# A change to a kernel

A Trainium2 kernel in raw Bass. Each change is traced through the code before it is run; then its result is given, and at the end why.

## The inputs

From the reference program:

~~~python
D_MODEL = 1024
BATCH = 1
SEQ = 128
DEPTH = 2
DEC_BATCH = 1
DEC_SEQ = 512
PAST_LEN = 128
GRID_W = 64
ROPE_BASE = 10000.0
NORM_EPS = 1e-6
Q_BLOCK = 128
F_GROUPS = 4
F_CH = 64
D_FOURIER = F_GROUPS * F_CH
DIFF_HEADS = 4
DIFF_DH = 64
D_DIFF = DIFF_HEADS * 2 * DIFF_DH
MLA_HEADS = 4
MLA_Q_RANK = 256
MLA_KV_RANK = 128
MLA_NOPE = 64
MLA_ROPE = 32
MLA_V = 64
D_MLA = MLA_HEADS * MLA_V
D_MIX = D_FOURIER + D_DIFF + D_MLA
IN_SPLITS = (D_FOURIER, D_DIFF, D_DIFF, D_DIFF, MLA_Q_RANK, MLA_KV_RANK, MLA_ROPE)
IN_COLS = sum(IN_SPLITS)
IN_OFFSETS = tuple(int(o) for o in np.cumsum(IN_SPLITS)[:-1])
N_EXPERTS = 16
EC_CAPACITY_FACTOR = 2
EXPERT_FF = 1024
N_MOD = 6
kernel_name = 'hybrid_fourier_diffattn_mla_ec_dit_step'
_drawn_inputs = setup_inputs
def setup_inputs(seed: int = 0) -> dict:
    key = jax.random.key(seed)
    ks = jax.random.split(key, 26)
    f32 = jnp.float32
    nrm = lambda k, shape, s=1.0: (jax.random.normal(k, shape, f32) * s)
    return {
        'x_prompt': nrm(ks[0], (BATCH, SEQ, D_MODEL)),
        'x_sample': nrm(ks[1], (DEC_BATCH, DEC_SEQ, D_MODEL)),
        'cache_diff_k': nrm(ks[2], (DEC_BATCH, DEPTH, PAST_LEN, DIFF_HEADS, 2 * DIFF_DH)),
        'cache_diff_v': nrm(ks[3], (DEC_BATCH, DEPTH, PAST_LEN, DIFF_HEADS, 2 * DIFF_DH)),
        'cache_mla_ckv': nrm(ks[4], (DEC_BATCH, DEPTH, PAST_LEN, MLA_KV_RANK)),
        'cache_mla_kpe': nrm(ks[5], (DEC_BATCH, DEPTH, PAST_LEN, MLA_ROPE)),
        'c': nrm(ks[6], (DEC_BATCH, D_MODEL)),
        'c_ctx': nrm(ks[7], (D_MODEL,)),
        'w_ada': nrm(ks[8], (DEPTH, D_MODEL, N_MOD * D_MODEL), 0.5 * D_MODEL ** -0.5),
        'b_ada': nrm(ks[9], (DEPTH, N_MOD * D_MODEL), 0.02),
        'g_attn': 1.0 + nrm(ks[10], (DEPTH, D_MODEL), 0.1),
        'g_ffn': 1.0 + nrm(ks[11], (DEPTH, D_MODEL), 0.1),
        'w_in': nrm(ks[12], (DEPTH, D_MODEL, IN_COLS), D_MODEL ** -0.5),
        'w_four': nrm(ks[13], (DEPTH, F_GROUPS, F_CH, F_CH), F_CH ** -0.5),
        'diff_lambda': nrm(ks[14], (DEPTH, 4, DIFF_DH), 0.1),
        'g_subln': 1.0 + nrm(ks[15], (DEPTH, 2 * DIFF_DH), 0.1),
        'g_mla_q': 1.0 + nrm(ks[16], (DEPTH, MLA_Q_RANK), 0.1),
        'w_mla_uq': nrm(ks[17], (DEPTH, MLA_Q_RANK, MLA_HEADS * (MLA_NOPE + MLA_ROPE)), MLA_Q_RANK ** -0.5),
        'g_mla_kv': 1.0 + nrm(ks[18], (DEPTH, MLA_KV_RANK), 0.1),
        'w_mla_ukv': nrm(ks[19], (DEPTH, MLA_KV_RANK, MLA_HEADS * (MLA_NOPE + MLA_V)), MLA_KV_RANK ** -0.5),
        'w_out': nrm(ks[20], (DEPTH, D_MIX, D_MODEL), D_MIX ** -0.5),
        'w_router': nrm(ks[21], (DEPTH, D_MODEL, N_EXPERTS), D_MODEL ** -0.5),
        'w_e_gate': nrm(ks[22], (DEPTH, N_EXPERTS, D_MODEL, EXPERT_FF), D_MODEL ** -0.5),
        'w_e_up': nrm(ks[23], (DEPTH, N_EXPERTS, D_MODEL, EXPERT_FF), D_MODEL ** -0.5),
        'w_e_down': nrm(ks[24], (DEPTH, N_EXPERTS, EXPERT_FF, D_MODEL), EXPERT_FF ** -0.5),
        'g_final': 1.0 + nrm(ks[25], (D_MODEL,), 0.1),
    }
def setup_inputs(seed=0):
    import zlib
    import numpy as np
    out = dict(_drawn_inputs(seed))
    spreads = {}
    factors = {'cache_mla_ckv': 7.161, 'cache_mla_kpe': 8.0, 'g_subln': 2.681, 'g_mla_q': 8.0}
    for name, (base, spread) in spreads.items():
        noise = np.random.default_rng([zlib.crc32(name.encode()), seed]).standard_normal(out[name].shape)
        drawn = base * np.exp(spread * noise) if base else spread * noise
        out[name] = jnp.asarray(drawn.astype(out[name].dtype))
    for name, factor in factors.items():
        out[name] = (out[name] * factor).astype(out[name].dtype)
    return out
~~~

## The kernel

This version passes the check below. Parts that the changes do not touch are left out, as marked.

~~~python
from contextlib import ExitStack
import numpy as np
import concourse.bass as bass
from concourse import mybir
F32 = mybir.dt.float32
F32R = mybir.dt.float32r
ALU = mybir.AluOpType
ACT = mybir.ActivationFunctionType
AX = mybir.AxisListType
P = 128
D = 1024
KD = D // P
DEPTH = 2
CTX, LAT, PAST = 128, 512, 128
TOK = CTX + LAT
NB = TOK // P
KEYS = LAT + PAST
GRID_W = 64
ROPE_BASE = 10000.0
EPS = 1e-6
HEADS = 4
DH = 64
NOPE, ROPE, VDIM = 64, 32, 64
QM = NOPE + ROPE
F_CH = 64
E_N = 16
PAIRS = E_N // 2
CAP = 2 * LAT // E_N
CAPX = 2 * CTX // E_N
SLOT_TOK = CAP + CAPX
# ... lines 31 to 35 left out
RING = 4
# ... lines 37 to 42 left out
K_ID, K_ROTD, K_ROTM = 0, 128, 256
K_ROPED = K_ROTM + QM
K_ROPEM = K_ROPED + 2 * LAT
K_CHAN = K_ROPEM + 2 * LAT
K_SEQX = K_CHAN + 2 * P
K_IOTA = K_SEQX + 2 * CTX
K_SLOT = K_IOTA + CAP
K_SLOTX = K_SLOT + 1
# ... lines 51 to 53 left out
GATE, UP, DOWN = range(3)
# ... lines 55 to 60 stand in the diff
UNITS = 22
# ... lines 62 to 68 stand in the diff
        self.sem, self.per, self.setup, self.step = sem, per, setup, step
    def at(self, turn, k):
        return turn * (self.per * self.step) + (self.setup + k) * self.step
def build(nc, a):
    ctx = ExitStack()
    with ctx:
        def sb(name, shape):
            return ctx.enter_context(nc.sbuf_tensor(name, shape, F32))
        def signal(name, per, setup=0, step=1):
            return Signal(ctx.enter_context(nc.semaphore(name)), per, setup, step)
        def reused(first, *later):
            for name, shape, dt in (first, *later):
                with nc.sbuf_tensor(name, shape, dt) as t:
                    yield t
        xT = sb("xT", [P, KD, TOK])
# ... lines 84 to 90 stand in the diff
        mod = sb("mod", [P, N_MOD * KD, 2])
        gain = sb("gain", [P, 2, KD, 2])
        condT = sb("condT", [P, 3 * KD])
        condP = sb("condP", [P, KD, 32])
        wuq = sb("wuq", [P, 2, HEADS * QM])
        wukv = sb("wukv", [P, HEADS * (NOPE + VDIM)])
        wfour = sb("wfour", [P, 2, P])
        wrt = sb("wrt", [P, KD, E_N])
        dlam = sb("dlam", [P, 4, DH])
        lamt = sb("lamt", [P, 2])
        lamw = sb("lamw", [P, 4])
        gsub = sb("gsub", [P, 1])
        cache_k = sb("cache_k", [P, HEADS * P])
        cache_v = sb("cache_v", [P, HEADS * P])
        cache_ckv = sb("cache_ckv", [P, P])
        cache_kpe = sb("cache_kpe", [P, QM])
        chanw = sb("chanw", [P, 2, 2, P])
        k_rows = sb("k_rows", [P, HEADS * P])
# ... lines 109 to 112 left out
        lg = sb("lg", [P, NB, E_N])
        lmax = sb("lmax", [P, NB])
# ... lines 115 to 129 stand in the diff
            n = int(np.prod(dims))
            v = arena[:, at:at + n]
            if len(dims) == 2:
                v = v.rearrange("p (a b) -> p a b", a=dims[0])
            if len(dims) == 3:
                v = v.rearrange("p (a b c) -> p a b c", a=dims[0], b=dims[1])
            return v
# ... lines 137 to 150 left out
        dprod = region(15008, 2, DH)
        yT = hT
# ... lines 153 to 164 stand in the diff
        cond_rows = region(0, P)[0:3 * KD, :]
        cond_e = region(P, P)[0:2 * KD, :]
        x_rows = hT[:, :, :].rearrange("p a b -> p (a b)").rearrange("p (b d) -> p b d", b=NB)
        ident = consts[:, K_ID:K_ID + P]
# ... lines 169 to 174 left out
        S = [ctx.enter_context(nc.psum_tensor(f"S{i}", [P, 1024], F32)) for i in range(2)]
        T = ctx.enter_context(nc.psum_tensor("T", [P, 1024], F32))
        U = ctx.enter_context(nc.psum_tensor("U", [P, 1024], F32))
        lat_bank = [T[:, 0:512], T[:, 512:1024]]
        ctx_bank = [U[:, 0:512], U[:, 512:1024]]
# ... lines 180 to 185 left out
        xt_ps, xt_sb = signal("xt_ps", 0, KD), signal("xt_sb", 0, KD)
# ... lines 187 to 193 stand in the diff
        gain_sb = signal("gain_sb", 1)
# ... lines 195 to 210 left out
        lam_prod, lam_exp, lam_done = signal("lam_prod", 1), signal("lam_exp", 1), signal("lam_done", 1)
# ... lines 212 to 216 left out
        lg_ps, lg_shift, lg_exp, aff_rows = (signal(n, 1) for n in ("lg_ps", "lg_shift", "lg_exp", "aff_rows"))
        aff_ps, pos_done, pr_ps = (signal(n, 1) for n in ("aff_ps", "pos_done", "pr_ps"))
        pr_sb = signal("pr_sb", 1, 1)
        hr_ps, hr_v, hr_a = signal("hr_ps", NB), signal("hr_v", NB), signal("hr_a", NB)
# ... lines 221 to 234 stand in the diff
        step_v = ctx.enter_context(nc.semaphore("step_v"))
# ... lines 236 to 238 left out
        def _(sp):
            sp.dma_start(consts[:, :], a["consts"]).then_inc(const_in.sem, 16)
            sp.dma_start(cond_rows[0:KD, :], a["c_ctx"].rearrange("(k p) -> k p", p=P)).then_inc(const_in.sem, 16)
            sp.dma_start(cond_rows[KD:2 * KD, :], a["c"].rearrange("b (k p) -> (b k) p", p=P)).then_inc(const_in.sem, 16)
            sp.dma_start(cond_rows[2 * KD:3 * KD, :], a["g_final"].rearrange("(k p) -> k p", p=P)).then_inc(const_in.sem, 16)
            sp.dma_start(x_rows[:, 0, :], a["x_prompt"].rearrange("b n d -> (b n) d")).then_inc(x_in.sem, 16)
# ... lines 245 to 273 stand in the diff
                        sp.wait_ge(done.sem, value)
                    rows = src.rearrange("(k p) n -> p k n", p=P)
                    n = rows.shape[2]
                    sp.dma_start(ring[:, i % RING, :, 0:n], rows).then_inc(slot_in[i % RING].sem, 16)
# ... lines 278 to 284 left out
                def pair_read(t, j):
# ... lines 286 to 293 stand in the diff
                load(CH_V, a["w_in"][l, :, C_V:C_CQ], dense_read(CH_MLA))
# ... lines 295 to 298 left out
                def expert_piece(pair, j):
                    later, j = divmod(j, PAIR_CHUNKS)
                    i, matrix, half = GROUPS_OF_PAIR[j]
# ... lines 302 to 333 left out
        def _(pe):
            pe.wait_ge(const_in.sem, const_in.at(0, 0))
# ... lines 336 to 341 stand in the diff
                for b in range(NB):
                    dst = ctx_bank[k % 2][:, 0:P] if b == 0 else lat_bank[k % 2][:, (b - 1) * P:b * P]
# ... lines 344 to 360 left out
            def wide_norm(l, which):
                for k in range(KD):
                    pe.wait_ge(sq_done.sem, sq_done.at(l, which * KD + k + 1))
                    flags = dict(start=(k == 0), stop=(k == KD - 1))
                    pe.matmul(sum_lat, ones[:, :], scr[:, k % 2, CTX:TOK], **flags)
# ... lines 366 to 372 stand in the diff
                    pe.wait_ge(adar_sb.sem, adar_sb.at(l, c + 1))
# ... lines 374 to 398 left out
                def turn_pairs(r, rows, unit):
                    pe.wait_ge(unit_lat.sem, unit_lat.at(l, unit + 1))
                    if r >= 1:
                        pe.wait_ge(rope_sb.sem, rope_sb.at(l, r))
# ... lines 403 to 408 stand in the diff
                    lat, cx = unit_banks(u)
# ... lines 410 to 636 left out
                def turn_lat(u):
                    pe.wait_ge(xg_rows.sem, xg_rows.at(u, 1))
                    for k in range(KD):
                        mm = pe.transpose(U[:, k * P:(k + 1) * P], slot_rows[:, k * P:(k + 1) * P], ident)
                    mm.then_inc(tl_ps.sem, 1)
# ... lines 642 to 649 stand in the diff
                pe.wait_ge(hr_a.sem, hr_a.at(l, NB))
# ... lines 651 to 662 stand in the diff
                        else:
                            out = S[half][0:SLOT_TOK, matrix * 512:(matrix + 1) * 512]
                        for piece in range(PIECES):
                            n = g * PIECES + piece
                            pe.wait_ge(lo_done.sem, lo_done.at(t, n + 1))
                            for kk in range(2):
                                k = 2 * piece + kk
                                x_hi = hm_hi[:, i, k, :] if matrix == DOWN else xs_hi[:, k, i, :]
                                x_lo = hm_lo[:, i, k, :] if matrix == DOWN else xs_lo[:, k, i, :]
                                w_low = ring_lo[:, g % RING, k, :]
# ... lines 673 to 681 stand in the diff
                            c0 = (j // 4) * 512 + (j % 4) * SLOT_TOK
                            mm = pe.transpose(U[:, c0:c0 + SLOT_TOK], hm_rows[i][0:SLOT_TOK, j * P:(j + 1) * P],
# ... lines 684 to 693 stand in the diff
                    gather_lat(u)
                    group(6)
                    gather_ctx(u)
                    group(7)
                    turn_lat(u)
# ... lines 699 to 730 stand in the diff
# ... lines 731 to 733 left out
                if b == 0:
                    pe.wait_ge(rms_done.sem, rms_done.at(DEPTH, 1))
# ... lines 736 to 739 left out
        def _(act):
# ... lines 741 to 755 left out
            def modulate(l, which):
                for k in range(KD):
# ... lines 758 to 761 left out
                    act.activation(hT[:, k, CTX:TOK], hT[:, k, CTX:TOK], ACT.Identity, bias=mod[:, sh, 1:2],
# ... lines 763 to 771 stand in the diff
                    act.wait_ge(adar_ps.sem, adar_ps.at(l, c + 1))
# ... lines 773 to 778 stand in the diff
                    act.wait_ge(unit_ps.sem, unit_ps.at(l, u + 1))
                    m = dst.shape[0]
                    act.activation(dst, ctx_bank[u % 2][0:m, 0:dst.shape[1]], ACT.Copy).then_inc(unit_ctx.sem, 1)
# ... lines 782 to 885 left out
                def high_lat(u):
                    act.wait_ge(tl_ps.sem, tl_ps.at(u, 1))
                    act.activation(xs_hi[:, :, :, 0:CAP], U[:, :].rearrange("p (k i c) -> p k i c", k=KD, i=2), ACT.Copy)\
                       .then_inc(xl_hi.sem, 1)
# ... lines 890 to 902 stand in the diff
                    def high_pieces(g):
# ... lines 904 to 912 stand in the diff
                            act.activation(w_hi[:, piece, :, :], ring[:, g % RING, 2 * piece:2 * piece + 2, :], ACT.Copy)\
                               .then_inc(hi_done.sem, 1)
                    def silu(i, half):
                        act.wait_ge(gr_ps.sem, gr_ps.at(t, 4 * i + 2 * half + 1))
                        act.activation(hm_rows[i][0:SLOT_TOK, half * 512:(half + 1) * 512], S[half][0:SLOT_TOK, 0:512], ACT.Silu)\
                           .then_inc(silu_done.sem, 1)
                    def high_middle(i):
                        act.wait_ge(th_ps.sem, th_ps.at(t, i + 1))
# ... lines 921 to 933 stand in the diff
# ... lines 934 to 945 left out
# ... lines 946 to 964 stand in the diff
                act.wait_ge(fin_ps.sem, b + 1)
                act.activation(arena[:, b * D + 512:(b + 1) * D], S[b % 2][:, 512:1024], ACT.Copy).then_inc(fin_a.sem, 1)
        @block.vector
        def _(ve):
            count = [0]
            def link(ins):
                count[0] += 1
                ins.then_inc(step_v, 1)
                ve.wait_ge(step_v, count[0])
# ... lines 974 to 986 left out
            def normalise(l, which):
                ve.wait_ge(rms_done.sem, rms_done.at(l, which + 1))
                for k in range(KD):
                    ve.tensor_tensor(hT[:, k, :], xT[:, k, :], rstd[:, :], ALU.mult).then_inc(xn_done.sem, 1)
# ... lines 991 to 1000 stand in the diff
# ... lines 1001 to 1007 left out
                for which in range(2):
                    g0 = N_MOD * KD + which * KD
                    s0 = (3 * which + 1) * KD
                    ins = ve.scalar_tensor_tensor(out=gain[:, which, :, :], in0=mod[:, s0:s0 + KD, :], scalar=1.0,
# ... lines 1012 to 1017 stand in the diff
                ve.tensor_tensor(gsub[:, :], vecT[:, N_VEC - 1:N_VEC], lamt[:, 1:2], ALU.mult).then_inc(lam_done.sem, 1)
# ... lines 1019 to 1035 left out
                def narrow_scale(n, dst, g_col):
                    ve.wait_ge(nrms_done.sem, nrms_done.at(l, n + 1))
                    for j, blk in enumerate(dst):
                        ins = ve.scalar_tensor_tensor(out=blk, in0=blk, scalar=g_col[:, j:j + 1], in1=rstd[:, :],
# ... lines 1040 to 1124 left out
                def residual(n, gate_block):
                    ve.scalar_tensor_tensor(out=xT[:, n, CTX:TOK], in0=lat_bank[n % 2], scalar=mod[:, gate_block + n, 1:2],
                                            in1=xT[:, n, CTX:TOK], op0=ALU.mult, op1=ALU.add)
                    return ve.scalar_tensor_tensor(out=xT[:, n, 0:CTX], in0=ctx_bank[n % 2][:, 0:CTX],
                                                   scalar=mod[:, gate_block + n, 0:1], in1=xT[:, n, 0:CTX],
                                                   op0=ALU.mult, op1=ALU.add)
# ... lines 1131 to 1162 left out
                link(ve.tensor_tensor(pos[:, :], pos[:, :], mask[0:E_N, :], ALU.mult))
                ve.tensor_scalar(pos[:, :], pos[:, :], -1.0, None, ALU.add).then_inc(pos_done.sem, 1)
                rows_of_h(NB - 1)
                ve.wait_ge(pr_ps.sem, pr_ps.at(l, 1))
                ve.tensor_copy(pos_rows[:, :, 0:E_N], T[:, 0:NB * E_N].rearrange("p (b e) -> p b e", b=NB)).then_inc(pr_sb.sem, 1)
                ve.memset(slotx_rows[:, :], 0.0)
                def choose(u, first):
                    ve.wait_ge(pr_sb.sem, pr_sb.at(l, 1))
                    link(ve.tensor_copy(cur[:, :, :], pos_rows[:, :, first]))
                    for i in range(2):
# ... lines 1173 to 1178 left out
                def low_lat(u):
                    ve.wait_ge(xl_hi.sem, xl_hi.at(u, 1))
                    ve.tensor_tensor(xs_lo[:, :, :, 0:CAP], U[:, :].rearrange("p (k i c) -> p k i c", k=KD, i=2),
                                     xs_hi[:, :, :, 0:CAP].bitcast(F32), ALU.subtract).then_inc(xl_lo.sem, 1)
# ... lines 1183 to 1228 stand in the diff
                    low_pieces(7)
                    low_pieces(8)
                    middle(1, 1)
# ... lines 1232 to 1252 stand in the diff
                                        in1=rstd[:, :], op0=ALU.mult, op1=ALU.mult).then_inc(xn_done.sem, 1)
            for b in range(NB):
                ve.wait_ge(fin_ps.sem, b + 1)
                ve.tensor_copy(arena[:, b * D:b * D + 512], S[b % 2][:, 0:512]).then_inc(fin_v.sem, 1)
# ... lines 1257 to 1263 left out
    rows = LAT // GRID_W
# ... lines 1265 to 1310 left out
    consts, seq, lam = _constants()
# ... lines 1312 to 1321 left out
~~~

## The check

Each version is built for the chip and then run in the instruction-level simulator with its race detector on. The run must end, and the outputs must be finite and agree with the reference within bounds. A version can fail by a data race, a semaphore race, a deadlock, NaN or inf, wrong values, a read of memory that it has not written, or a refusal by the build. The simulator fills memory that was never written with NaN and refuses most reads of bytes that still belong to an earlier tile.

## Change 1, to the kernel above

~~~diff
--- before.py
+++ after.py
@@ -55,6 +55,7 @@
 GROUPS_OF_PAIR = [(0, GATE, 0), (0, UP, 0), (0, GATE, 1), (0, UP, 1), (1, GATE, 0), (1, UP, 0), (1, GATE, 1), (1, UP, 1),
                   (0, DOWN, 0), (0, DOWN, 1), (1, DOWN, 0), (1, DOWN, 1)]
 PIECES = 4
+YE_AT = 5664
 SPLIT_AT = 10144
 ARENA = SPLIT_AT + 4 * KD * 2 * SLOT_TOK
 XROW = 32
@@ -62,7 +63,7 @@
 ROPES = 13
 ATT_IT = HEADS * NB
 GROUPS = 3 * ATT_IT
-SMALL = 19
+VECS, SMALL = 6, 13
 OUTS = 4
 class Signal:
     def __init__(self, sem, per, setup=0, step=1):
@@ -84,7 +85,8 @@
         consts = sb("consts", [P, K_W])
         ones = sb("ones", [P, P])
         scr = sb("scr", [P, 2, TOK])
-        rstd = sb("rstd", [P, TOK])
+        rstd, back = reused(("rstd", [P, TOK], F32), ("back", [P, LAT], F32R))
+        ctx.enter_context(nc.sbuf_tensor("rstd_place", [P, TOK], F32))
         rope_a = sb("rope_a", [P, 2, LAT])
         vec_rows = sb("vec_rows", [N_VEC, P])
         vecT = sb("vecT", [P, N_VEC])
@@ -115,15 +117,18 @@
         top8 = sb("top8", [E_N, 8])
         pos_rows = sb("pos_rows", [P, NB, E_N + 2])
         cur = sb("cur", [P, NB, 2])
-        sel = sb("sel", [E_N, 2, CAP])
-        selx = sb("selx", [E_N, 2, XROW])
+        cur_gate = sb("cur_gate", [P, NB, 2])
+        gates = sb("gates", [SLOT_TOK, 2])
         ring, ring_lo = reused(("ring", [P, RING, KD, 512], F32), ("ring_lo", [P, RING, KD, 512], F32R))
         ctx.enter_context(nc.sbuf_tensor("ring_place", [P, RING, KD, 512], F32))
         hT, w_hi = reused(("hT", [P, KD, TOK], F32), ("w_hi", [P, PIECES, 2, 512], F32R))
         ctx.enter_context(nc.sbuf_tensor("hT_place", [P, KD, TOK], F32))
         with nc.sbuf_tensor("arena", [P, ARENA], F32) as arena:
             pass
-        ctx.enter_context(nc.sbuf_tensor("arena_front", [P, SPLIT_AT], F32))
+        ctx.enter_context(nc.sbuf_tensor("arena_front", [P, YE_AT], F32))
+        ye_hi, yex, ye_lo = (ctx.enter_context(nc.sbuf_tensor(n, [P, D], F32R)) for n in ("ye_hi", "yex", "ye_lo"))
+        backx = ctx.enter_context(nc.sbuf_tensor("backx", [P, CTX], F32R))
+        ctx.enter_context(nc.sbuf_tensor("arena_middle", [P, SPLIT_AT - YE_AT - 3 * D - CTX], F32))
         xs_hi, xs_lo = (ctx.enter_context(nc.sbuf_tensor(n, [P, KD, 2, SLOT_TOK], F32R)) for n in ("xs_hi", "xs_lo"))
         hm_hi, hm_lo = (ctx.enter_context(nc.sbuf_tensor(n, [P, 2, KD, SLOT_TOK], F32R)) for n in ("hm_hi", "hm_lo"))
         def region(at, *dims):
@@ -153,12 +158,12 @@
         h_rows = region(0, NB, D)
         pick = region(5120, 4, 2 * CAP)
         pickx = region(5632, 2 * CAPX)
-        backx = region(5664, CTX)
-        slot_rows = region(5792, D)
-        slotx_rows = region(6816, D)
-        hm_rows = [scr[:, :, :].rearrange("p a b -> p (a b)")[:, 0:D], region(7840, D)]
-        back = rstd[:, 0:LAT]
+        slot_rows = region(YE_AT, D)
+        slotx_rows = region(YE_AT + D, D)
+        hm_rows = [scr[:, :, :].rearrange("p a b -> p (a b)")[:, 0:D], region(YE_AT + 2 * D, D)]
         aff = region(8864, TOK)
+        sel = k_rows[0:E_N, 0:2 * CAP].rearrange("e (i c) -> e i c", i=2)
+        selx = k_rows[0:E_N, 2 * CAP:2 * CAP + 4 * XROW].rearrange("e (a i c) -> e a i c", a=2, i=2)
         pos = region(9504, TOK)[0:E_N, :]
         work = region(7840, TOK)
         mask = region(5792, TOK)
@@ -187,7 +192,7 @@
         cond_exp, cond_silu = signal("cond_exp", 0, 1), signal("cond_silu", 0, 1)
         cond_ps, cond_sb = signal("cond_ps", 0, 1), signal("cond_sb", 0, 1)
         slot_in = [signal(f"slot_in{i}", LAYER_CHUNKS // RING, 0, 16) for i in range(RING)]
-        small_in = signal("small_in", SMALL, 0, 16)
+        vec_in, small_in = signal("vec_in", VECS, 0, 16), signal("small_in", SMALL, 0, 16)
         vec_ps, vec_sb = signal("vec_ps", 1), signal("vec_sb", 1)
         adar_ps, adar_sb = signal("adar_ps", ADA_CHUNKS), signal("adar_sb", ADA_CHUNKS)
         ada_ps, ada_sb = signal("ada_ps", ADA_CHUNKS), signal("ada_sb", ADA_CHUNKS)
@@ -221,14 +226,16 @@
         pick_done, lg_rows, xg_rows = (signal(n, 1) for n in ("pick_done", "lat_rows_sb", "ctx_rows_sb"))
         gl_ps, gx_ps, tl_ps, tx_ps = (signal(n, 1) for n in ("gl_ps", "gx_ps", "tl_ps", "tx_ps"))
         xl_hi, xl_lo, xx_hi, xx_lo = (signal(n, 1) for n in ("xl_hi", "xl_lo", "xx_hi", "xx_lo"))
-        sel_done, sl_ps, sx_ps = (signal(n, 1) for n in ("sel_done", "sl_ps", "sx_ps"))
-        gatel_sb, gatex_sb, backl_done, backx_done = (signal(n, 1) for n in ("gatel_sb", "gatex_sb", "backl_done", "backx_done"))
+        gate_cols, gate_ps, gate_sb = (signal(n, 1) for n in ("gate_cols", "gate_ps", "gate_sb"))
+        sel_done, place_ps, back_done = (signal(n, 1) for n in ("sel_done", "place_ps", "back_done"))
         hi_done, lo_done = (signal(n, 12 * PIECES) for n in ("hi_done", "lo_done"))
-        piece_ps = signal("piece_ps", 12 * (PIECES - 1))
+        piece_ps = signal("piece_ps", 12 * (PIECES - 1), PIECES - 1)
         gr_ps = signal("gr_ps", 12, RING)
         silu_done, hm_done = signal("silu_done", 4), signal("hm_done", 4)
         th_ps, hh_done, hl_done = signal("th_ps", 2), signal("hh_done", 2), signal("hl_done", 2)
-        ye_sb = signal("ye_sb", 4)
+        t_clear = signal("t_clear", 1)
+        ye0_hi, ye0_lo = signal("ye0_hi", 2), signal("ye0_lo", 2)
+        ye1_hi, rows_done = signal("ye1_hi", 2), signal("rows_done", 1)
         add_ps, add_sb = signal("add_ps", KD), signal("add_sb", KD, 1)
         fin_ps, fin_v, fin_a = signal("fin_ps", NB), signal("fin_v", NB), signal("fin_a", NB)
         y_out = signal("y_out", 2, 0, 16)
@@ -245,29 +252,19 @@
             sp.dma_start(x_rows[:, 1:NB, :], a["x_sample"].rearrange("b (j p) d -> p (b j) d", p=P)).then_inc(x_in.sem, 16)
             sp.wait_ge(fill_done.sem, 5)
             with sp.Fori(0, DEPTH) as l:
+                def vec(dst, src):
+                    sp.dma_start(dst, src).then_inc(vec_in.sem, 16)
                 def small(dst, src):
                     sp.dma_start(dst, src).then_inc(small_in.sem, 16)
                 sp.wait_ge(pr_sb.sem, pr_sb.at(l, 0))
                 r = N_MOD * KD
-                small(vec_rows[0:r, :], a["b_ada"][l].rearrange("(k p) -> k p", p=P))
-                small(vec_rows[r:r + KD, :], a["g_attn"][l].rearrange("(k p) -> k p", p=P))
-                small(vec_rows[r + KD:r + 2 * KD, :], a["g_ffn"][l].rearrange("(k p) -> k p", p=P))
+                vec(vec_rows[0:r, :], a["b_ada"][l].rearrange("(k p) -> k p", p=P))
+                vec(vec_rows[r:r + KD, :], a["g_attn"][l].rearrange("(k p) -> k p", p=P))
+                vec(vec_rows[r + KD:r + 2 * KD, :], a["g_ffn"][l].rearrange("(k p) -> k p", p=P))
                 r += 2 * KD
-                small(vec_rows[r:r + 2, :], a["g_mla_q"][l].rearrange("(k p) -> k p", p=P))
-                small(vec_rows[r + 2:r + 3, :], a["g_mla_kv"][l].rearrange("(k p) -> k p", p=P))
-                small(vec_rows[r + 3:r + 4, :], a["g_subln"][l].rearrange("(k p) -> k p", p=P))
-                small(dlam[:, :, :], a["diff_lambda"][l].partition_broadcast(P))
-                small(lamt[:, :], a["lam_init"][l].partition_broadcast(P))
-                small(wuq[:, :, :], a["w_mla_uq"][l].rearrange("(k p) n -> p k n", p=P))
-                small(wukv[:, :], a["w_mla_ukv"][l])
-                small(cache_ckv[:, :], a["cache_mla_ckv"][0, l])
-                small(cache_kpe[:, NOPE:QM], a["cache_mla_kpe"][0, l])
-                small(cache_k[:, :], a["cache_diff_k"][0, l].rearrange("t h d -> t (h d)"))
-                small(cache_v[:, :], a["cache_diff_v"][0, l].rearrange("t h d -> t (h d)"))
-                for j in range(4):
-                    half = (j % 2) * F_CH
-                    small(wfour[half:half + F_CH, j // 2, half:half + F_CH], a["w_four"][l, j])
-                small(wrt[:, :, :], a["w_router"][l].rearrange("(k p) e -> p k e", p=P))
+                vec(vec_rows[r:r + 2, :], a["g_mla_q"][l].rearrange("(k p) -> k p", p=P))
+                vec(vec_rows[r + 2:r + 3, :], a["g_mla_kv"][l].rearrange("(k p) -> k p", p=P))
+                vec(vec_rows[r + 3:r + 4, :], a["g_subln"][l].rearrange("(k p) -> k p", p=P))
                 def load(i, src, last_read):
                     if last_read:
                         done, value = last_read
@@ -286,8 +283,23 @@
                     return gr_ps, gr_ps.at(t, j + 1)
                 def dense(c, src):
                     load(c, src, dense_read(c - RING) if c >= RING else pair_read(l * PAIRS, c - RING))
+                def small_weights():
+                    small(dlam[:, :, :], a["diff_lambda"][l].partition_broadcast(P))
+                    small(lamt[:, :], a["lam_init"][l].partition_broadcast(P))
+                    small(wuq[:, :, :], a["w_mla_uq"][l].rearrange("(k p) n -> p k n", p=P))
+                    small(wukv[:, :], a["w_mla_ukv"][l])
+                    small(cache_ckv[:, :], a["cache_mla_ckv"][0, l])
+                    small(cache_kpe[:, NOPE:QM], a["cache_mla_kpe"][0, l])
+                    small(cache_k[:, :], a["cache_diff_k"][0, l].rearrange("t h d -> t (h d)"))
+                    small(cache_v[:, :], a["cache_diff_v"][0, l].rearrange("t h d -> t (h d)"))
+                    for j in range(4):
+                        half = (j % 2) * F_CH
+                        small(wfour[half:half + F_CH, j // 2, half:half + F_CH], a["w_four"][l, j])
+                    small(wrt[:, :, :], a["w_router"][l].rearrange("(k p) e -> p k e", p=P))
                 for c in range(ADA_CHUNKS):
                     dense(c, a["w_ada"][l, :, c * 512:(c + 1) * 512])
+                    if c == RING - 1:
+                        small_weights()
                 dense(CH_MLA, a["w_in"][l, :, C_CQ:C_END])
                 dense(CH_Q, a["w_in"][l, :, C_Q:C_K])
                 dense(CH_K, a["w_in"][l, :, C_K:C_V])
@@ -336,6 +348,7 @@
             pe.wait_ge(fill_done.sem, 5)
             pe.wait_ge(x_in.sem, x_in.at(0, 0))
             pe.sem_inc(gr_ps.sem, RING)
+            pe.sem_inc(piece_ps.sem, PIECES - 1)
             for k in range(KD):
                 if k >= 2:
                     pe.wait_ge(xt_sb.sem, k - 1)
@@ -366,7 +379,7 @@
                     pe.matmul(sum_ctx, ones[:, :], scr[:, k % 2, 0:CTX], **flags).then_inc(sq_used.sem, 1)
             with pe.Fori(0, DEPTH) as l:
                 turn = l * (LAYER_CHUNKS // RING * 16)
-                pe.wait_ge(small_in.sem, small_in.at(l + 1, 0))
+                pe.wait_ge(vec_in.sem, vec_in.at(l + 1, 0))
                 pe.transpose(misc_bank[:, 0:N_VEC], vec_rows[:, :], ident[0:N_VEC, 0:N_VEC]).then_inc(vec_ps.sem, 1)
                 wide_norm(l, 0)
                 def fold(c):
@@ -403,6 +416,7 @@
                     m = rot_diff if rows == slice(0, P) else rot_mla
                     pe.matmul(rot_bank[rows, :], m[rows, rows], rope_a[rows, r % 2, :], start=True, stop=True)\
                       .then_inc(rope_ps.sem, 1)
+                pe.wait_ge(small_in.sem, small_in.at(l + 1, 0))
                 w = slot(turn, CH_MLA)
                 pe.wait_ge(h_done.sem, h_done.at(l, KD))
                 for u, c0, m in ((0, 0, P), (1, P, P), (2, 2 * P, P), (3, C_END - C_CQ - QM, QM)):
@@ -642,8 +656,7 @@
                 def turn_ctx(u):
                     n = 2 * CAPX
                     for k in range(KD):
-                        r = P if k == 0 else n
-                        mm = pe.transpose(U[:, k * n:k * n + r], slotx_rows[0:r, k * P:(k + 1) * P], ident[0:r, 0:r])
+                        mm = pe.transpose(S[0][:, k * n:(k + 1) * n], slotx_rows[0:n, k * P:(k + 1) * P], ident[0:n, 0:n])
                     mm.then_inc(tx_ps.sem, 1)
                 u = l * (PAIRS + 1)
                 pe.wait_ge(hr_v.sem, hr_v.at(l, NB))
@@ -651,12 +664,19 @@
                 gather_lat(u)
                 gather_ctx(u)
                 turn_lat(u)
-                pe.wait_ge(xl_lo.sem, xl_lo.at(u, 1))
                 turn_ctx(u)
+                def scatter(v, n):
+                    if n >= 2:
+                        pe.wait_ge(add_sb.sem, add_sb.at(v, n - 1))
+                    cols = slice(n * P, (n + 1) * P)
+                    pe.matmul(lat_bank[n % 2], ye_hi[:, cols], back[:, :], start=True, stop=False)
+                    pe.matmul(lat_bank[n % 2], ye_lo[:, cols], back[:, :], start=False, stop=True)
+                    pe.matmul(ctx_bank[n % 2][:, 0:CTX], yex[:, cols], backx[:, :], start=True, stop=True)\
+                      .then_inc(add_ps.sem, 1)
                 with pe.Fori(0, PAIRS) as pair:
                     t = l * PAIRS + pair
                     u = l * (PAIRS + 1) + pair + 1
-                    def group(g):
+                    def group(g, between={}):
                         i, matrix, half = GROUPS_OF_PAIR[g]
                         if matrix == DOWN:
                             out = T[0:SLOT_TOK, half * 512:(half + 1) * 512]
@@ -673,9 +693,9 @@
                                 pe.matmul(out, x_lo, w_hi[:, piece, kk, :], start=(k == 0), stop=False)
                                 pe.matmul(out, x_hi, w_hi[:, piece, kk, :], start=False, stop=False)
                                 mm = pe.matmul(out, x_hi, w_low, start=False, stop=(k == KD - 1))
-                            if piece < PIECES - 1:
-                                mm.then_inc(piece_ps.sem, 1)
-                        mm.then_inc(gr_ps.sem, 1)
+                            mm.then_inc(piece_ps.sem if piece < PIECES - 1 else gr_ps.sem, 1)
+                            if piece in between:
+                                scatter(u - 1, between[piece])
                     def turn_middle(i):
                         pe.wait_ge(hm_done.sem, hm_done.at(t, 2 * i + 2))
                         for j in range(KD):
@@ -684,10 +704,24 @@
                                               ident[0:SLOT_TOK, 0:SLOT_TOK])
                         mm.then_inc(th_ps.sem, 1)
                     pe.wait_ge(xx_lo.sem, xx_lo.at(u - 1, 1))
-                    for g in range(4):
-                        group(g)
+                    group(0)
+                    pe.wait_ge(gate_cols.sem, gate_cols.at(t, 1))
+                    for i in range(2):
+                        out = U[:, 256 + i:257 + i]
+                        for b in range(4):
+                            pe.matmul(out[0:CAP, :], pick[:, b, i * CAP:(i + 1) * CAP], cur_gate[:, b + 1, i:i + 1],
+                                      start=(b == 0), stop=(b == 3))
+                        mm = pe.matmul(out[CAP:SLOT_TOK, :], pickx[:, i * CAPX:(i + 1) * CAPX], cur_gate[:, 0, i:i + 1],
+                                       start=True, stop=True)
+                    mm.then_inc(gate_ps.sem, 1)
+                    pe.wait_ge(rows_done.sem, rows_done.at(u - 1, 1))
+                    pe.wait_ge(gate_sb.sem, gate_sb.at(t, 1))
+                    group(1, {1: 0, 3: 1})
+                    group(2, {1: 2, 3: 3})
+                    group(3, {1: 4, 3: 5})
                     pe.wait_ge(hm_done.sem, hm_done.at(t, 1))
-                    group(4)
+                    group(4, {0: 6, 2: 7})
+                    pe.wait_ge(add_sb.sem, add_sb.at(u - 1, KD))
                     turn_middle(0)
                     group(5)
                     pe.wait_ge(hl_done.sem, hl_done.at(t, 1))
@@ -699,32 +733,22 @@
                     group(8)
                     pe.wait_ge(xl_lo.sem, xl_lo.at(u, 1))
                     turn_middle(1)
+                    turn_ctx(u)
                     group(9)
                     pe.wait_ge(hl_done.sem, hl_done.at(t, 2))
-                    turn_ctx(u)
-                    pe.wait_ge(ye_sb.sem, ye_sb.at(t, 1))
+                    pe.wait_ge(ye0_lo.sem, ye0_lo.at(t, 1))
                     group(10)
-                    pe.wait_ge(xx_lo.sem, xx_lo.at(u, 1))
                     pe.wait_ge(sel_done.sem, sel_done.at(t, 1))
-                    lat_sel = sel[:, :, :].rearrange("e i c -> e (i c)")
-                    ctx_sel = selx[:, :, :].rearrange("e i c -> e (i c)")
-                    pe.matmul(U[:, 0:LAT], lat_sel, pos[:, CTX:TOK], start=True, stop=True)
-                    pe.matmul(U[:, 512:512 + LAT], lat_sel, aff[0:E_N, CTX:TOK], start=True, stop=True).then_inc(sl_ps.sem, 1)
-                    pe.wait_ge(ye_sb.sem, ye_sb.at(t, 2))
+                    pe.matmul(U[:, 0:LAT], sel[:, :, :].rearrange("e i c -> e (i c)"), pos[:, CTX:TOK], start=True, stop=True)
+                    pe.matmul(U[:, 512:512 + CTX], selx[:, :, :, :].rearrange("e a i c -> e (a i c)"), pos[:, 0:CTX],
+                              start=True, stop=True).then_inc(place_ps.sem, 1)
+                    pe.wait_ge(ye0_lo.sem, ye0_lo.at(t, 2))
                     group(11)
-                    pe.wait_ge(backl_done.sem, backl_done.at(t, 1))
-                    pe.matmul(U[0:2 * XROW, 0:CTX], ctx_sel, pos[:, 0:CTX], start=True, stop=True)
-                    pe.matmul(U[0:2 * XROW, 512:512 + CTX], ctx_sel, aff[0:E_N, 0:CTX], start=True, stop=True)\
-                      .then_inc(sx_ps.sem, 1)
-                    pe.wait_ge(backx_done.sem, backx_done.at(t, 1))
-                    pe.wait_ge(ye_sb.sem, ye_sb.at(t, 4))
-                    for n in range(KD):
-                        if n >= 2:
-                            pe.wait_ge(add_sb.sem, add_sb.at(t, n - 1))
-                        pe.matmul(lat_bank[n % 2], slot_rows[:, n * P:(n + 1) * P], back, start=True, stop=True)
-                        pe.matmul(ctx_bank[n % 2][:, 0:CTX], slotx_rows[0:2 * XROW, n * P:(n + 1) * P], backx[0:2 * XROW, :],
-                                  start=True, stop=True).then_inc(add_ps.sem, 1)
-                    pe.wait_ge(add_sb.sem, add_sb.at(t, KD))
+                u = l * (PAIRS + 1) + PAIRS
+                pe.wait_ge(rows_done.sem, rows_done.at(u, 1))
+                for n in range(KD):
+                    scatter(u, n)
+                pe.wait_ge(add_sb.sem, add_sb.at(u, KD))
             wide_norm(DEPTH, 0)
             pe.wait_ge(xn_done.sem, xn_done.at(DEPTH, KD))
             for b in range(NB):
@@ -763,9 +787,7 @@
                                    scale=gain[:, which, k, 1:2]).then_inc(h_done.sem, 1)
             act.wait_ge(xt_sb.sem, KD)
             with act.Fori(0, DEPTH) as l:
-                act.wait_ge(lam_prod.sem, lam_prod.at(l, 1))
-                act.activation(lamw[:, 0:2], lamw[:, 0:2], ACT.Exp).then_inc(lam_exp.sem, 1)
-                act.wait_ge(add_sb.sem, add_sb.at(l * PAIRS, 0))
+                act.wait_ge(add_sb.sem, add_sb.at(l * (PAIRS + 1), 0))
                 squares(l, 0)
                 root(D, sq_used.sem, sq_used.at(l, KD), l, 1, rms_done.sem)
                 for c in range(ADA_CHUNKS):
@@ -773,6 +795,8 @@
                     if c >= 2:
                         act.wait_ge(ada_ps.sem, ada_ps.at(l, c - 1))
                     act.activation(scr[:, c % 2, 0:512], lat_bank[c % 2], ACT.Copy).then_inc(adar_sb.sem, 1)
+                act.wait_ge(lam_prod.sem, lam_prod.at(l, 1))
+                act.activation(lamw[:, 0:2], lamw[:, 0:2], ACT.Exp).then_inc(lam_exp.sem, 1)
                 act.wait_ge(gain_sb.sem, gain_sb.at(l, 1))
                 modulate(l, 0)
                 def ctx_copy(u, dst):
@@ -890,13 +914,18 @@
                 def high_ctx(u):
                     act.wait_ge(tx_ps.sem, tx_ps.at(u, 1))
                     act.activation(xs_hi[:, :, :, CAP:SLOT_TOK],
-                                   U[:, 0:KD * 2 * CAPX].rearrange("p (k i c) -> p k i c", k=KD, i=2), ACT.Copy)\
+                                   S[0][:, 0:KD * 2 * CAPX].rearrange("p (k i c) -> p k i c", k=KD, i=2), ACT.Copy)\
                        .then_inc(xx_hi.sem, 1)
                 u = l * (PAIRS + 1)
                 copy_lat_rows(u)
                 copy_ctx_rows(u)
                 high_lat(u)
                 high_ctx(u)
+                def out_rows(i, half, done):
+                    cols = slice(half * 512, (half + 1) * 512)
+                    act.activation(ye_hi[i * CAP:(i + 1) * CAP, cols], T[0:CAP, cols], ACT.Copy)
+                    act.activation(yex[i * XROW:i * XROW + CAPX, cols], T[CAP:SLOT_TOK, cols], ACT.Copy)\
+                       .then_inc(done.sem, 1)
                 with act.Fori(0, PAIRS) as pair:
                     t = l * PAIRS + pair
                     u = l * (PAIRS + 1) + pair + 1
@@ -904,9 +933,7 @@
                         act.wait_ge(slot_in[g % RING].sem,
                                     (l * LAYER_CHUNKS + DENSE_CHUNKS + pair * PAIR_CHUNKS) * (16 // RING) + (g // RING + 1) * 16)
                         for piece in range(PIECES):
-                            if g == 0:
-                                pass
-                            elif piece < PIECES - 1:
+                            if piece < PIECES - 1:
                                 act.wait_ge(piece_ps.sem, piece_ps.at(t, (g - 1) * (PIECES - 1) + piece + 1))
                             else:
                                 act.wait_ge(gr_ps.sem, gr_ps.at(t, g))
@@ -921,13 +948,13 @@
                         act.activation(hm_hi[:, i, :, :].rearrange("p (b j) c -> p b (j c)", b=2),
                                        U[:, :].rearrange("p (b n) -> p b n", b=2)[:, :, 0:4 * SLOT_TOK], ACT.Copy)\
                            .then_inc(hh_done.sem, 1)
-                    def out_rows(i, half):
-                        act.wait_ge(gr_ps.sem, gr_ps.at(t, 9 + 2 * i + half))
-                        cols = slice(half * 512, (half + 1) * 512)
-                        act.activation(slot_rows[i * CAP:(i + 1) * CAP, cols], T[0:CAP, cols], ACT.Copy)
-                        act.activation(slotx_rows[i * XROW:i * XROW + CAPX, cols], T[CAP:SLOT_TOK, cols], ACT.Copy)\
-                           .then_inc(ye_sb.sem, 1)
                     high_pieces(0)
+                    act.wait_ge(gr_ps.sem, gr_ps.at(t, 0))
+                    act.wait_ge(t_clear.sem, t_clear.at(l, 1))
+                    out_rows(1, 0, ye1_hi)
+                    out_rows(1, 1, ye1_hi)
+                    act.wait_ge(gate_ps.sem, gate_ps.at(t, 1))
+                    act.activation(gates[:, :], U[0:SLOT_TOK, 256:258], ACT.Copy).then_inc(gate_sb.sem, 1)
                     high_pieces(1)
                     silu(0, 0)
                     high_pieces(2)
@@ -946,19 +973,17 @@
                     high_lat(u)
                     high_pieces(9)
                     high_middle(1)
+                    high_ctx(u)
+                    act.wait_ge(gr_ps.sem, gr_ps.at(t, 9))
+                    out_rows(0, 0, ye0_hi)
                     high_pieces(10)
-                    high_ctx(u)
-                    out_rows(0, 0)
-                    out_rows(0, 1)
+                    act.wait_ge(gr_ps.sem, gr_ps.at(t, 10))
+                    out_rows(0, 1, ye0_hi)
                     high_pieces(11)
-                    act.wait_ge(sl_ps.sem, sl_ps.at(t, 1))
-                    act.activation(rope_a[:, 0, :], U[:, 512:1024], ACT.Copy).then_inc(gatel_sb.sem, 1)
-                    out_rows(1, 0)
-                    act.wait_ge(sx_ps.sem, sx_ps.at(t, 1))
-                    act.activation(rope_a[0:2 * XROW, 1, 0:CTX], U[0:2 * XROW, 512:512 + CTX], ACT.Copy).then_inc(gatex_sb.sem, 1)
-                    out_rows(1, 1)
-                    act.wait_ge(gr_ps.sem, gr_ps.at(t, 12))
-            act.wait_ge(add_sb.sem, add_sb.at(DEPTH * PAIRS, 0))
+                act.wait_ge(gr_ps.sem, gr_ps.at((l + 1) * PAIRS, 0))
+                out_rows(1, 0, ye1_hi)
+                out_rows(1, 1, ye1_hi)
+            act.wait_ge(add_sb.sem, add_sb.at(DEPTH * (PAIRS + 1), 0))
             squares(DEPTH, 0)
             root(D, sq_used.sem, sq_used.at(DEPTH, KD), DEPTH, 1, rms_done.sem)
             for b in range(NB):
@@ -991,10 +1016,6 @@
             with ve.Fori(0, DEPTH) as l:
                 ve.sem_clear(step_v)
                 count[0] = 0
-                ve.wait_ge(small_in.sem, small_in.at(l + 1, 0))
-                pairs = dlam[:, :, :].rearrange("p (a b) d -> p a b d", b=2)
-                link(ve.tensor_tensor(dprod[:, :, :], pairs[:, :, 0, :], pairs[:, :, 1, :], ALU.mult))
-                ve.reduce_sum(lamw[:, 0:2], dprod[:, :, :], AX.X).then_inc(lam_prod.sem, 1)
                 ve.wait_ge(vec_ps.sem, vec_ps.at(l, 1))
                 ve.tensor_copy(vecT[:, :], misc_bank[:, 0:N_VEC]).then_inc(vec_sb.sem, 1)
                 ve.wait_ge(vec_sb.sem, vec_sb.at(l, 1))
@@ -1012,6 +1033,10 @@
                                                   in1=vecT[:, g0:g0 + KD].unsqueeze(2).broadcast_to([P, KD, 2]),
                                                   op0=ALU.add, op1=ALU.mult)
                 ins.then_inc(gain_sb.sem, 1)
+                ve.wait_ge(small_in.sem, small_in.at(l + 1, 0))
+                pairs = dlam[:, :, :].rearrange("p (a b) d -> p a b d", b=2)
+                link(ve.tensor_tensor(dprod[:, :, :], pairs[:, :, 0, :], pairs[:, :, 1, :], ALU.mult))
+                ve.reduce_sum(lamw[:, 0:2], dprod[:, :, :], AX.X).then_inc(lam_prod.sem, 1)
                 ve.wait_ge(lam_exp.sem, lam_exp.at(l, 1))
                 link(ve.scalar_tensor_tensor(out=lamw[:, 2:3], in0=lamw[:, 1:2], scalar=lamw[:, 0:1], in1=lamt[:, 0:1],
                                                 op0=ALU.subtract, op1=ALU.subtract))
@@ -1183,46 +1208,72 @@
                 def low_ctx(u):
                     ve.wait_ge(xx_hi.sem, xx_hi.at(u, 1))
                     ve.tensor_tensor(xs_lo[:, :, :, CAP:SLOT_TOK],
-                                     U[:, 0:KD * 2 * CAPX].rearrange("p (k i c) -> p k i c", k=KD, i=2),
+                                     S[0][:, 0:KD * 2 * CAPX].rearrange("p (k i c) -> p k i c", k=KD, i=2),
                                      xs_hi[:, :, :, CAP:SLOT_TOK].bitcast(F32), ALU.subtract).then_inc(xx_lo.sem, 1)
+                def low_rows(i, half, hi_ready):
+                    ve.wait_ge(*hi_ready)
+                    cols = slice(half * 512, (half + 1) * 512)
+                    ve.tensor_tensor(ye_lo[i * CAP:(i + 1) * CAP, cols], T[0:CAP, cols],
+                                     ye_hi[i * CAP:(i + 1) * CAP, cols].bitcast(F32), ALU.subtract)
+                    at = i * XROW
+                    return ve.tensor_tensor(yex[2 * XROW + at:2 * XROW + at + CAPX, cols], T[CAP:SLOT_TOK, cols],
+                                            yex[at:at + CAPX, cols].bitcast(F32), ALU.subtract)
+                def add_back(v, n):
+                    ve.wait_ge(add_ps.sem, add_ps.at(v, n + 1))
+                    residual(n, 5 * KD).then_inc(add_sb.sem, 1)
                 u = l * (PAIRS + 1)
                 choose(u, slice(0, 2))
                 low_lat(u)
                 low_ctx(u)
+                ve.memset(slot_rows[:, :], 0.0)
+                ve.memset(slotx_rows[:, :], 0.0)
+                ve.memset(region(YE_AT + 2 * D, D + CTX), 0.0)
+                ve.memset(rstd[:, 0:LAT], 0.0)
+                ve.memset(T[0:SLOT_TOK, :], 0.0).then_inc(t_clear.sem, 1)
                 with ve.Fori(0, PAIRS) as pair:
                     t = l * PAIRS + pair
                     u = l * (PAIRS + 1) + pair + 1
                     ve.sem_clear(step_v)
                     count[0] = 0
-                    def low_pieces(g):
+                    def low_pieces(g, between={}):
                         for piece in range(PIECES):
                             ve.wait_ge(hi_done.sem, hi_done.at(t, g * PIECES + piece + 1))
                             k = slice(2 * piece, 2 * piece + 2)
                             ve.tensor_tensor(ring_lo[:, g % RING, k, :], ring[:, g % RING, k, :],
                                              w_hi[:, piece, :, :].bitcast(F32), ALU.subtract).then_inc(lo_done.sem, 1)
+                            if piece in between:
+                                add_back(u - 1, between[piece])
                     def middle(i, half):
                         ve.wait_ge(silu_done.sem, silu_done.at(t, 2 * i + half + 1))
                         ve.wait_ge(gr_ps.sem, gr_ps.at(t, 4 * i + 2 * half + 2))
                         rows = hm_rows[i][0:SLOT_TOK, half * 512:(half + 1) * 512]
-                        ve.tensor_tensor(rows, S[half][0:SLOT_TOK, 512:1024], rows, ALU.mult).then_inc(hm_done.sem, 1)
+                        ve.scalar_tensor_tensor(out=rows, in0=S[half][0:SLOT_TOK, 512:1024], scalar=gates[:, i:i + 1], in1=rows,
+                                                op0=ALU.mult, op1=ALU.mult).then_inc(hm_done.sem, 1)
                     def low_middle(i):
                         ve.wait_ge(hh_done.sem, hh_done.at(t, i + 1))
                         ve.tensor_tensor(hm_lo[:, i, :, :].rearrange("p (b j) c -> p b (j c)", b=2),
                                          U[:, :].rearrange("p (b n) -> p b n", b=2)[:, :, 0:4 * SLOT_TOK],
                                          hm_hi[:, i, :, :].bitcast(F32).rearrange("p (b j) c -> p b (j c)", b=2),
                                          ALU.subtract).then_inc(hl_done.sem, 1)
+                    ve.wait_ge(aff_rows.sem, aff_rows.at(l, 1))
+                    ve.tensor_copy(cur_gate[:, :, :], lg[:, :, bass.ds(pair * 2, 2)]).then_inc(gate_cols.sem, 1)
                     low_pieces(0)
+                    low_rows(1, 0, (ye1_hi.sem, ye1_hi.at(u - 1, 1)))
+                    low_rows(1, 1, (ye1_hi.sem, ye1_hi.at(u - 1, 2))).then_inc(rows_done.sem, 1)
+                    low_pieces(1)
+                    ve.wait_ge(gate_sb.sem, gate_sb.at(t, 1))
                     choose(u, bass.ds(pair * 2 + 2, 2))
-                    ve.tensor_copy(selx[:, :, :], ident[0:E_N, bass.ds(pair * 2, 2)].unsqueeze(2).broadcast_to([E_N, 2, XROW]))
+                    for copy in range(2):
+                        ve.tensor_copy(selx[:, copy, :, :],
+                                       ident[0:E_N, bass.ds(pair * 2, 2)].unsqueeze(2).broadcast_to([E_N, 2, XROW]))
                     ve.tensor_copy(sel[:, :, :], ident[0:E_N, bass.ds(pair * 2, 2)].unsqueeze(2).broadcast_to([E_N, 2, CAP]))\
                       .then_inc(sel_done.sem, 1)
-                    low_pieces(1)
-                    low_pieces(2)
+                    low_pieces(2, {1: 0, 3: 1})
                     middle(0, 0)
-                    low_pieces(3)
-                    low_pieces(4)
+                    low_pieces(3, {1: 2, 3: 3})
+                    low_pieces(4, {1: 4, 3: 5})
                     middle(0, 1)
-                    low_pieces(5)
+                    low_pieces(5, {0: 6, 2: 7})
                     low_middle(0)
                     low_pieces(6)
                     middle(1, 0)
@@ -1232,21 +1283,21 @@
                     low_lat(u)
                     low_pieces(9)
                     low_middle(1)
+                    low_ctx(u)
+                    low_rows(0, 0, (ye0_hi.sem, ye0_hi.at(t, 1))).then_inc(ye0_lo.sem, 1)
                     low_pieces(10)
-                    low_ctx(u)
+                    low_rows(0, 1, (ye0_hi.sem, ye0_hi.at(t, 2))).then_inc(ye0_lo.sem, 1)
                     low_pieces(11)
-                    ve.wait_ge(gatel_sb.sem, gatel_sb.at(t, 1))
-                    ve.scalar_tensor_tensor(out=back, in0=U[:, 0:LAT], scalar=consts[:, K_SLOT:K_SLOT + 1],
-                                            in1=rope_a[:, 0, :], op0=ALU.is_equal, op1=ALU.mult).then_inc(backl_done.sem, 1)
-                    ve.wait_ge(gatex_sb.sem, gatex_sb.at(t, 1))
-                    ve.scalar_tensor_tensor(out=backx[0:2 * XROW, :], in0=U[0:2 * XROW, 0:CTX],
-                                            scalar=consts[0:2 * XROW, K_SLOTX:K_SLOTX + 1],
-                                            in1=rope_a[0:2 * XROW, 1, 0:CTX], op0=ALU.is_equal, op1=ALU.mult)\
-                      .then_inc(backx_done.sem, 1)
-                    for n in range(KD):
-                        ve.wait_ge(add_ps.sem, add_ps.at(t, n + 1))
-                        residual(n, 5 * KD).then_inc(add_sb.sem, 1)
-                    ve.wait_ge(add_sb.sem, add_sb.at(t, KD))
+                    ve.wait_ge(place_ps.sem, place_ps.at(t, 1))
+                    ve.tensor_scalar(back[:, :], U[:, 0:LAT], consts[:, K_SLOT:K_SLOT + 1], None, ALU.is_equal)
+                    ve.tensor_scalar(backx[:, :], U[:, 512:512 + CTX], consts[:, K_SLOTX:K_SLOTX + 1], None, ALU.is_equal)\
+                      .then_inc(back_done.sem, 1)
+                u = l * (PAIRS + 1) + PAIRS
+                low_rows(1, 0, (ye1_hi.sem, ye1_hi.at(u, 1)))
+                low_rows(1, 1, (ye1_hi.sem, ye1_hi.at(u, 2))).then_inc(rows_done.sem, 1)
+                for n in range(KD):
+                    add_back(u, n)
+                ve.wait_ge(add_sb.sem, add_sb.at(u, KD))
             ve.wait_ge(rms_done.sem, rms_done.at(DEPTH, 1))
             for k in range(KD):
                 ve.scalar_tensor_tensor(out=hT[:, k, :], in0=xT[:, k, :], scalar=condT[:, 2 * KD + k:2 * KD + k + 1],
~~~

### Trace

1. The hunks, in order.
- Constants: `YE_AT = 5664`, `VECS, SMALL = 6, 13`.
- `back` becomes an F32R alias of `rstd`. `sel` and `selx` move onto `k_rows`. `cur_gate` and `gates` are new.
- The arena is split: `ye_hi`, `yex`, `ye_lo` sit at 5664, 6688, 7712 and `backx` at 8736. They alias `slot_rows`, `slotx_rows` and `hm_rows[1]`.
- Semaphores: new `vec_in`, `gate_*`, `place_ps`, `back_done`, `t_clear`, `ye0_hi`, `ye0_lo`, `ye1_hi`, `rows_done`. `piece_ps` gets setup 3.
- SP: the small weights load after chunk 3.
- PE: the `small_in` wait moves, `turn_ctx` writes `S[0]`, gate matmuls write `U[:, 256:258]`, and `scatter` is deferred into the next pair, with a tail.
- ACT: the lambda exp moves, `out_rows(1, *)` is deferred, a `gates` copy is added, and the trailing `gr_ps` wait goes.
- DVE: new `low_rows`, `add_back`, five memsets, a gated `middle`, and `back`/`backx` built by `is_equal`.

2. Counts.
- `vec` is called 6 times. `small` is called 8 + 4 + 1 = 13 times. Both match the constants.
- `add_sb`, `rows_done` and `ye1_hi` run 9 turns a layer (8 pairs and the tail), indexed by `u - 1` or `v`. The tail index is `l * 9 + 8`, which fits.
- `ye0_*`, `gate_*` and `place_ps` run 8 turns, indexed by `t`.
- At g = 0, `piece_ps.at(t, -3 + piece + 1)` is 36t + 1 to 36t + 3. At t = 0 `sem_inc(piece_ps, 3)` meets it. Later it names pieces 0 to 2 of the previous group 11.
- Arena: 5664 + 3072 + 128 = 8864, where `aff` starts, and `arena_middle` is 1280. The total is unchanged.

3. Can the moved loads deadlock? SP issues `small_weights` after `dense(3)`, which waits only on the previous layer's `gr_ps`. DVE waits on `small_in` after `gain_sb`, and ACT waits on `lam_prod` after the ada copies. `lam_prod` needs only the ada work and `small_in`, so the chain SP, DVE, ACT ends without a cycle.

4. Can the interleaved scatter deadlock?
- PE `scatter(n >= 2)` waits for `add_sb` at n - 1, that is for `add_back(n - 2)`.
- `scatter(2)` follows piece 1 of group 2. DVE issues `add_back(0)` after low piece 1 of group 2, and it needs `scatter(0)` from group 1. That is met.
- `scatter(6)` follows group 4 piece 0 and needs `add_back(4)`, placed after low piece 1 of group 4. That piece needs ACT's high piece 1, which waits on group 3 only.
- `scatter(7)` needs `add_back(5)`, placed after low piece 3 of group 4, which needs `gr_ps` of group 3.
- The wait `add_sb.at(u - 1, KD)` needs low piece 2 of group 5, which needs `piece_ps` of group 4, already issued.
- `rows_done` needs `ye1_hi`, which ACT gives before `high_pieces(1)`. Every wait points backwards.

5. The removed wait `xl_lo` before `turn_ctx` in the prologue guarded `U`. `turn_ctx` now writes `S[0]`, and group 0 waits on `xx_lo` before it overwrites that bank. In the loop, `turn_ctx(u)` follows `turn_middle(1)`, which waited for `hm_done` 4, so the readers of `S[0]` are done. The gate matmuls into `U` follow `xx_lo`, which `low_ctx` raises after `low_lat`.

6. The prologue memsets on DVE follow `low_ctx(u)` with no wait between them.
- `ve.memset(slot_rows)` overwrites the input of `turn_lat`. `low_lat` waited on `xl_hi`, which follows `tl_ps`, so those reads are finished.
- `slotx_rows` is read by `turn_ctx`, and the chain `tx_ps`, `xx_hi` orders it.
- `t_clear` rides on the last memset, and ACT waits for it before `out_rows(1, 0)`.

7. Which name first writes what pair 0 reads?
- The SBUF memsets write under the names `arena` and `rstd`.
- In pair 0, `out_rows(1, *)` writes `ye_hi[64:128]` and `yex[32:48]`. `low_rows(1, *)` writes `ye_lo[64:128]` and `yex[96:112]`.
- `scatter(u - 1, 0)` then reads `ye_hi[:, cols]` and `back[:, :]` on all 128 partitions.
- `ye_hi[0:64]` has no write under that name until `out_rows(0, 0)` late in pair 0. `back` and `backx` are first written under their names at the end of pair 0.
- So the matmul reads bytes last written as `arena` and as `rstd`. Rows 16:32, 48:64, 80:96 and 112:128 of `yex` are never written as `yex` at all.

8. Does the simulator count these as bytes of an earlier tile?
- The passing code reads `w_hi`, `ring_lo` and `xs_hi` only after writing them under those names, so it offers no case of a new name read before its own write.
- It does show cross-name traffic: `ring_lo` overwrites `ring`, DMA rewrites `ring`, and `hT` is rewritten after `w_hi`. Each read there follows a write under the same name.
- The read of `back` after a memset of `rstd` is the first read that breaks this pattern, and it is the read of an earlier tile's bytes that the check refuses.
- The build is a second exposure: an F32R matmul operand is fed by an F32 memset. The Trainium skill does not say whether the build objects.

9. Is `back_done` waited on? It is incremented after the `is_equal` pair, and no printed line waits on it.
- `scatter` in the next pair waits on `rows_done`, raised by a later DVE instruction, so PE is ordered through DVE's queue. The Trainium skill (PSUM — Partial Sum Buffer) states that VectorE's queue is strict FIFO.
- The DVE reads of `U` must precede the next pair's gate matmuls. Those wait on `gate_cols`, raised by the copy that follows the `is_equal` pair on DVE.
- Both rest on the same in-order completion, so they close.

10. The aliased rows in the loop.
- `copy_lat_rows(u)` writes `slot_rows` over `ye_hi` after `gl_ps`. `gather_lat` follows the wait `add_sb.at(u - 1, KD)`, so the scatter reads are done.
- `copy_ctx_rows` writes rows 0:32 of `slotx_rows` over `yex`. Its body is left out. Rows 16:32 of `yex` then hold token data under the name `arena`, which repeats the fault of step 7 from pair 1 on.
- `hm_rows[1]` covers `ye_lo`. `low_rows(0, *)` rewrites 0:64 after `hh_done` 2, and `low_rows(1, *)` rewrites 64:128.

11. `T` banks.
- `out_rows(0, 0)` reads bank 0 while group 9 writes bank 1. Group 10 waits on `ye0_lo` 1 and group 11 on `ye0_lo` 2.
- `low_rows` reads only after ACT's increment, so ACT and DVE do not share a bank at once.
- `low_rows` has one PSUM input and one SBUF input, which is legal.
- `sel` overwrites `k_rows`. The DMA that reads `k_rows` out and its completion wait are left out.
- The rows of `K_SLOTX` above 64 are set in `_constants`, which is left out and untouched by the diff. That could give wrong values later.

12. Weighing. Counts, waits and banks close, with `back_done` unused but covered by `rows_done`. The first fault met, on every schedule, is `scatter(0, 0)` in layer 0, pair 0, reading `ye_hi[0:64]` and `back` whose bytes were last written as `arena` and `rstd`. A build refusal or a race on `k_rows` is possible but rests on unseen lines. The forecast is a refused read of another tile's bytes.

Verdict before the run: it reads memory that it has not written, or goes out of bounds (chance of passing: 24 in 100).

### Result

The version read memory that it had not written, or went out of bounds.

~~~text
RuntimeError: Attempt to read data for sbuf tensor ye_hi (id: 53) accessed memory that's potentially conflicting with
  - arena (line 126, 
~~~

## Trying a fix

Steps 7 and 8 found it: the message, cut after `arena (line 126,`, names `ye_hi`, whose rows 0:64 were cleared as `slot_rows`. Step 10 names the `yex` repeat. Each operand needs its zeros under its own name, and `yex` again after every `turn_ctx`.

~~~diff
--- before.py
+++ after.py
@@ -976,4 +976,5 @@
                     high_ctx(u)
                     act.wait_ge(gr_ps.sem, gr_ps.at(t, 9))
+                    act.wait_ge(xx_lo.sem, xx_lo.at(u, 1))
                     out_rows(0, 0, ye0_hi)
                     high_pieces(10)
@@ -1208,4 +1209,5 @@
                 def low_ctx(u):
                     ve.wait_ge(xx_hi.sem, xx_hi.at(u, 1))
+                    ve.tensor_scalar(yex[:, :], consts[:, 0:D], 0.0, None, ALU.mult)
                     ve.tensor_tensor(xs_lo[:, :, :, CAP:SLOT_TOK],
                                      S[0][:, 0:KD * 2 * CAPX].rearrange("p (k i c) -> p k i c", k=KD, i=2),
@@ -1226,8 +1228,6 @@
                 low_lat(u)
                 low_ctx(u)
-                ve.memset(slot_rows[:, :], 0.0)
-                ve.memset(slotx_rows[:, :], 0.0)
-                ve.memset(region(YE_AT + 2 * D, D + CTX), 0.0)
-                ve.memset(rstd[:, 0:LAT], 0.0)
+                for zeroed, n in ((ye_hi, D), (ye_lo, D), (backx, CTX), (back, LAT)):
+                    ve.tensor_scalar(zeroed[:, :], consts[:, 0:n], 0.0, None, ALU.mult)
                 ve.memset(T[0:SLOT_TOK, :], 0.0).then_inc(t_clear.sem, 1)
                 with ve.Fori(0, PAIRS) as pair:
~~~

All operands of `scatter` now get their zeros as F32R tensors of their own name, from finite constants. `xx_hi` puts the `yex` clear after `turn_ctx` has read `slotx_rows`; the new `xx_lo` wait puts it before `out_rows(0, 0, ye0_hi)`, without a cycle. No count or space changes. Still open are the unprinted `K_SLOTX` rows, the reuse of `k_rows` and later races that the first refusal may have hidden. A pass is likelier than not. Chance of passing: 76 in 100.

The patched version passed the check.

The run confirms the three hunks together, not any alone (not run on a chip). For `ye_hi` and `back` the zeros stay the same, so the patch quiets the check. The clear of `yex` on each turn is new work and rests on a guess at the left-out `copy_ctx_rows`. Its `xx_lo` wait gives up the overlap of `out_rows(0, 0, ye0_hi)` with `low_ctx(u)`. Placing `slotx_rows` on bytes outside `yex` would make both the repeated clear and this wait unnecessary.

## Why change 1 failed

The rule comes from the check and the result: in most reads, this matmul's among them, bytes must be read under the name that last wrote them. Before the change each matmul operand made in F32R, such as `xs_hi` or `w_hi`, was written under its own name before it was read, as step 8 says, and the scatter read the views of `arena` and `rstd` themselves.

By the code, a chip would read zeros here, ordered by `t_clear`, `ye1_hi` and `rows_done`, so only the checker objects to this read (not run).

The trace in hindsight. The forecast was right. Step 7 decided it by listing the writers under each name.

Step 8 is false in calling the read of `back` "the first read that breaks this pattern": the same matmul also reads `ye_hi`, which the result names. Step 8's doubt about the build is settled, since the failing version was built and ran as far as that read.

Step 10's second fault, on `yex` rows 16:32, rests on the left-out `copy_ctx_rows`. The patched version clears `yex` in every `low_ctx`, so no run shows whether the fault was real. Step 11's doubts on `k_rows` and `K_SLOTX` rested on left-out lines. The patched version keeps both unchanged, which settles them for the simulator. The unwaited `back_done` of step 9 also remains there.

To carry over. When a change lays a new SBUF tensor over bytes of an older one, check at each read, and again after any write through the old name, that every byte read was last written under the new name. A memset through the old name leaves the right values but the simulator refuses most such reads, as it did here.
